# A change to a kernel

A Trainium2 kernel in Tile. Each change is traced through the code before it is run; then its result is given, and at the end why.

## The reference

~~~python
import numpy as np
def setup_inputs():
    m, k, n = 4096, 4096, 4096
    return {
        "a": np.random.randn(m, k).astype(np.float32),
        "b": np.random.randn(k, n).astype(np.float32),
        "bias": np.random.randn(n).astype(np.float32),
    }
def reference(a: np.ndarray, b: np.ndarray, bias: np.ndarray) -> np.ndarray:
    return np.tanh(np.matmul(a, b) + bias)
import numpy as _np_drawn
_drawn = setup_inputs
def setup_inputs():
    _np_drawn.random.seed(43460892)
    return _drawn()
~~~

## The kernel

This version passes the check below. Parts that the changes do not touch are left out, as marked.

~~~python
from contextlib import ExitStack
import concourse.bass as bass
import concourse.tile as tile
from concourse import mybir
from concourse._compat import with_exitstack
from concourse.bass import ds
P = 128
QP = 32
NB = 512
NCW = 2 * NB
T = 16
TB = 4
TP = T // 2
PLAIN = 3
WARM = 8
fp32 = mybir.dt.float32
fp16 = mybir.dt.float16
bf16 = mybir.dt.bfloat16
ADD = mybir.AluOpType.add
SUB = mybir.AluOpType.subtract
MUL = mybir.AluOpType.mult
TANH = mybir.ActivationFunctionType.Tanh
COPY = mybir.ActivationFunctionType.Copy
PRODUCTS = {
    0: ("m2", "s2", "b11"),
    2: ("m5", "s5", "b22"),
    4: ("m3", "a11", "d3"),
    5: ("m1", "s1", "d1"),
    6: ("m4", "a22", "d4"),
    8: ("m6", "s6", "e6"),
    10: ("m7", "s7", "e7"),
}
SLOTS = 7
LEAD = 3
FIRST = {0: 6, 2: 0, 4: 4, 5: 5, 6: 2, 8: 8, 10: 10}
LAST = (ds(0, 384), ds(384, 128))
TWICE = {1: ("m3", "m4"), 2: ("m3", "m4"), 3: ("m3", "m4")}
TWO = {"m3": ("a11", "d3", "c", 0), "m4": ("a22", "d4", "d", 1), "m6": ("s6", "e6", "w", None),
       "m2": ("s2", "b11", "z", None), "m5": ("s5", "b22", "d", None), "m7": ("s7", "e7", "d", None)}
STREAMED = (1,)
STREAM = ((1, 1), (0, 0), "d3", "d4", "d1", "e7", "e6")
FOUR = ((0, 0), "t1", (1, 0), "t2", "t3", (1, 1), "t4")
ADDED = {
    2: {("m2", "t3"): (-8, -4), ("m6", "t3"): (3, 6)},
    3: {("m2", "t3"): (-12, -10), ("m6", "t3"): (2, 5)},
}
STAGED = {2: (-6, -3, 0, 2, 5, 7), 3: (-8, -6, -4, 1, 4, 7)}
ASIDE = {2: (-9, -7, -5, -2, 4, 6), 3: (-12, -7, -10, -2, 6, 4)}
SAVED = {2: (-8, -5, -4, -2, -1, 1, 3, 5)}
SPARED = (1,)
S6_AT = 2
AWAY = {"m5": -14, "m7": -3}
FORMED = (10, 11, 12, 13), (15, 16, 17, 18)
AHEAD = (), ("a21", "a11")
KEPT_AT = {
    ("m5", "t1"): -7, ("m5", "t3"): -6, ("m5", "t2"): -1, ("m5", "t4"): 1,
    ("m7", "t1"): -4, ("m7", "t2"): 2, ("m7", "t3"): 3, ("m7", "t4"): 4,
}
FOURS = {2: 2, 3: 2}
CAST = {3: (-106, -103, -100, -97, -94, -91, -88, -85, -82, -79, -76, -73, -70, -67, -64, -61)}
BACK = {
    ("m4", "t3"): 5, ("m3", "t3"): 12, ("m7", "t3"): 1,
    ("b12", 0): 12, ("b12", 1): 12, ("b21", 0): 18, ("b21", 1): 18,
    ("b11", 0): 6, ("e6", 0): 2, ("e6", 1): 8, ("m5", "t3"): 12,
}
PLACE = {
    "m3": {"s2": 0, "s5": 1, "s1": 2, "s6": 3, "s7": 0},
    "m4": {"s2": 1, "s5": 2, "s1": 0, "s6": 3, "s7": 1},
    "m6": {"s2": 0, "s5": 2, "s1": 1, "s6": 3, "s7": 2},
}
OVER = {"e6": (0, 1), "e7": (1, 0)}
OVER_FOUR = {"t3": (0, 1)}
HALF = (ds(0, NB // 2), ds(NB // 2, NB // 2))
QUADS = ("a11", "a12", "a21", "a22")
SUMS = {
    "s2": ("a21", "a22", SUB), "s5": ("a12", "a11", SUB), "s1": ("a22", "a11", SUB),
    "s6": ("s2", "s1", ADD), "s7": ("s1", "s5", SUB),
}
ORDER = "ABCCBAABCCBAABCCBAABCCBA"
ROWS = {"A": (0, 1), "B": (2, 3), "C": (4, 5)}
CTILES = (("e7_2", "e6_2"), ("e7_3", "e6_3"))
# ... lines 82 to 89 left out
):
    nc = tc.nc
    M, K = a.shape
    K2, N = b.shape
    assert (M, K, K2, N) == (4096, 4096, 4096, 4096)
    NC = N // NCW
    NP = M // (2 * P)
    KQ = K // 4
    singles = ctx.enter_context(tc.tile_pool(name="singles", bufs=1))
    bops = ctx.enter_context(tc.tile_pool(name="bops", bufs=1))
    quads = ctx.enter_context(tc.tile_pool(name="quads", bufs=2))
    sums = ctx.enter_context(tc.tile_pool(name="sums", bufs=2))
    spare = ctx.enter_context(tc.tile_pool(name="spare", bufs=1))
    wide = ctx.enter_context(tc.tile_pool(name="wide", bufs=8))
    temps = ctx.enter_context(tc.tile_pool(name="temps", bufs=2))
    outs = ctx.enter_context(tc.tile_pool(name="outs", bufs=3))
    halves = ctx.enter_context(tc.tile_pool(name="halves", bufs=1))
    psum = ctx.enter_context(tc.tile_pool(name="psum", bufs=1, space=bass.MemoryType.PSUM))
    dram = ctx.enter_context(tc.tile_pool(name="dram", bufs=1, space=bass.MemoryType.DRAM))
    ctx.enter_context(tc.manual_schedule())
    def tt(out_, in0, in1, op):
        nc.vector.tensor_tensor(out=out_, in0=in0, in1=in1, op=op)
    zeros = singles.tile([P, NB // 2], fp16, name="zeros")
    idle = bops.tile([P, NB], fp16, name="idle", tag="d4_3")
    ident = singles.tile([P, P], fp16, name="ident")
    scratch = [dram.tile([P, 4, T, P], fp16, name=f"scratch_{i}") for i in range(NP)]
    def bank(n, s, what):
        two = items[n][2] is not None
        if what == "w":
            return banks[5 + 2 * (n % 2)]
        if what == "z":
            return banks[4 + 2 * (n % 2) + (s if two else 0)]
        return banks[(0 if what == "d" else 2) + (s if two else n % 2)]
    items = []
    for c in range(NC):
        order = list(range(NP)) if c % 2 == 0 else list(range(NP - 1, -1, -1))
        duo = tuple(order[:2])
        if c > 0:
            items += [(c, duo, 0, True), (c, duo, 1, True)]
        items += [(c, (i,), None, False) for i in order[2 if c else PLAIN:-2]]
        duo = tuple(reversed(order[-2:]))
# ... lines 131 to 157 left out
    def beginning(n):
        return begins.get(items[n][0], len(items))
    def by_two(n, what):
        return what in twos.get(n, ())
    def again(n):
        return items[n][3]
    def stays(n):
        return n + 2 < len(items) and items[n + 2][3]
    def natural(n):
        c, pairs, part, _ = items[n]
        return not again(n) and (c == 0 or (c == 1 and pairs[0] not in early))
    def kept(n):
        c, pairs, part, _ = items[n]
        return natural(n) and (c == 1 or pairs[0] in early)
    nat, aset = {}, {}
    def load_nat(n, r):
        c, pairs, part, _ = items[n]
        for u in range(2):
            if n < LEAD:
                tl = wide.tile([P, 4, KQ // 2], fp16, name="nat", tag="wide")
# ... lines 178 to 183 left out
            elif part is None:
                tl = wide.tile([P, 2, KQ], fp16, name="nat", tag="wide")
# ... lines 186 to 191 left out
            else:
                tl = wide.tile([P, 4, KQ // 2], fp16, name="nat", tag="wide")
# ... lines 194 to 200 left out
    def quad(n, name):
        if name not in aset[n]:
            pool, tag = (wide, "wide") if (n, name) in guests else (quads, name)
            aset[n][name] = pool.tile([P, T, P], fp16, name=name, tag=tag)
        return aset[n][name]
# ... lines 206 to 218 left out
    def turn(n, name, u):
        c, pairs, part, _ = items[n]
        r, h = int(name[1]) - 1, int(name[2]) - 1
        src = nat[n, r, u].rearrange("P mb (b h k) -> P mb b h k", h=2, k=TB * QP)[:, :, :, h, :]
        if part is None and n >= LEAD:
            dst = quad(n, name)[:, :, ds(u * 2 * QP, 2 * QP)]
        else:
            dst = quad(n, name)[:, ds(u * TP, TP), :]
        transpose(dst, src, h == 0 and not part and not (u and n < LEAD))
    def stored(n, name):
        c, pairs, part, _ = items[n]
        i = QUADS.index(name)
        if part is None:
            return [(quad(n, name), scratch[pairs[0]][:, i, :, :])]
        return [
            (quad(n, name)[:, ds(s * TP, TP), :], scratch[p][:, i, ds(part * TP, TP), :])
            for s, p in enumerate(pairs)
        ]
    def keep(n, name):
        if kept(n):
            for here, there in stored(n, name):
                nc.sync.dma_start(out=there, in_=here)
    def fetch(n, name):
        for here, there in stored(n, name):
            nc.sync.dma_start(out=here, in_=there)
    turns = [0]
    early_fetch = set()
    def new_sum(shape, dt, name, n=None):
        pool = sums
        if n is None or not (by_two(n, "m6") or by_two(n - 2, "m6") or n in fours or items[n][0] in FOURS and (not again(n) or items[n][2] in SPARED) and n < beginning(n)):
            turns[0] += 1
            pool = spare if turns[0] % 3 == 0 else sums
        return pool.tile(shape, dt, name=name, tag="sum")
    def by_four(x):
        return x if len(x.shape) == 4 else x.rearrange("p (a b) m -> p a b m", b=TB)
    def asum(n, name, half=None):
        s = aset[n]
        over = {"s2": "a21", "s5": "a12", "s6": "a21", "s7": "a12"}.get(name)
        if name == "s1" and n in fours:
            over = "a11"
# ... lines 259 to 275 left out
    side = bops.tile([P, TB, NCW], fp16, name="side", tag="side")
    def new_bop(name, blk):
        if blk == 0 and name in ("b11", "e6"):
            bop[name, blk] = side[:, :, ds(0 if name == "b11" else NB, NB)]
        else:
            bop[name, blk] = bops.tile([P, TB, NB], fp16, name=f"{name}_{blk}", tag=f"{name}_{blk}")
        return bop[name, blk]
    cast = {}
    def cast_b(c, blk, h, j):
        cast[c, blk, h, j] = dram.tile([P, TB, NB], fp16, name=f"cast_{c}_{blk}_{h}_{j}")
        load_b(cast[c, blk, h, j], c, blk, h, j)
    def load_b(dst, c, blk, h, j, nt=TB):
        there = cast.get((c, blk, h, j))
        if there is not None and there is not dst:
            nc.gpsimd.dma_start(out=dst, in_=there)
# ... lines 291 to 300 left out
    def load_raw(name, c, blk):
        raw[name, blk] = wide.tile([P, TB, NB], fp16, name=name, tag="wide")
        nt = TB // 2 if c == 2 and name == "b21" else TB
        load_b(raw[name, blk], c, blk, *((0, 1) if name == "b12" else (1, 0)), nt)
    def load_op(name, c, blk):
        load_b(new_bop(name, blk), c, blk, *((0, 0) if name == "b11" else (1, 1)))
    def bsum(name, blk):
        x, y, op = {
            "d3": ("b12", "b22", ADD), "d1": ("b11", "b22", SUB), "d4": ("b11", "b21", ADD),
            "e6": ("b11", "b12", ADD), "e7": ("b21", "b22", ADD),
        }[name]
        x, y = (bop[i, blk] if (i, blk) in bop else raw[i, blk] for i in (x, y))
        tt(new_bop(name, blk), x, y, op)
    bias_bc = singles.tile([P, NCW], fp32, name="bias_bc")
    def load_bias(c):
        nb = NB if c == NC - 1 else NCW
        for n0 in range(0, NCW, nb):
            src = bias[ds(c * NCW + n0, nb)]
            nc.sync.dma_start(
                out=bias_bc[:, ds(n0, nb)],
                in_=bass.AP(tensor=src.tensor, offset=src.offset, ap=[[0, P], *src.ap]),
            )
    def bias_parts():
        x = bops.tile([2 * QP, 2, NB], fp32, name="x", tag="d1_1")
        parts = bops.tile([2 * QP, 3, NB], bf16, name="parts", tag="d4_1")
        pick = bops.tile([2 * QP, 2, P], bf16, name="pick", tag="e6_1")
        nc.vector.memset(idle, 0.0)
        nc.vector.memset(ident, 1.0)
        nc.vector.memset(x[:, 0], 0.0)
        nc.sync.dma_start(out=x[::QP, 0], in_=bias[:NCW].rearrange("(j n) -> j n", n=NB))
        nc.vector.memset(pick, 0.0)
        for j in range(2):
            nc.vector.memset(pick[ds(j * QP, 1), j], 1.0)
        return x, parts, pick
    def split_bias(i, x, parts, pick):
        if i == 0:
            nc.vector.tensor_scalar(
                out=parts[:, 0], in0=x[:, 0], scalar1=3e38, scalar2=-3e38,
                op0=mybir.AluOpType.min, op1=mybir.AluOpType.max,
            )
            tt(x[:, 1], x[:, 0], parts[:, 0], SUB)
        else:
            nc.vector.tensor_copy(parts[:, 1], x[:, 1])
            tt(parts[:, 2], x[:, 1], parts[:, 1], SUB)
    def spread_bias(x, parts, pick):
        ps = [psum.tile([P, NB], fp32, name="spread", tag=f"ps_{4 + j}") for j in range(2)]
        for i in range(3):
            for j in range(2):
                nc.tensor.matmul(ps[j], pick[:, j], parts[:, i], start=i == 0, stop=i == 2)
        for j in range(2):
            nc.scalar.copy(bias_bc[:, ds(j * NB, NB)], ps[j])
    state, asides = {}, {}
    def last_product(n, left, right):
        c, (pair,), part, _ = items[n]
        st = state[n, 0]
        for to, half, queue in ((st["v"], LAST[0], nc.sync), (st["w"], LAST[1], nc.scalar)):
            for t in range(T):
                nc.tensor.matmul(
                    to[:, half], aset[n][left][:, t, :], bop[right, t // TB][:, t % TB, half],
                    start=False, stop=t == T - 1, skip_group_check=True,
                )
            o = new_out()
# ... lines 363 to 393 left out
    def store(o, pair, r, c, j):
        nc.sync.dma_start(
            out=out[ds((2 * pair + r) * P, P), ds(c * NCW + j * NB, NB)], in_=o
        )
    def new_out():
        return outs.tile([P, NB], fp32, name="o", tag="o")
    def result(src, *where):
        o = new_out()
        nc.scalar.activation(o, src, TANH)
        store(o, *where)
    def after(n, s, what, st):
# ... lines 405 to 407 left out
        if what == "m2":
# ... lines 409 to 411 left out
            if by_two(n, "m4") and n not in firsts:
                st["ds"] = temps.tile([P, NB], fp32, name="ds", tag="ds")
# ... lines 414 to 416 left out
            st["s"] = temps.tile([P, NB], fp32, name="s", tag="sc")
# ... lines 418 to 426 left out
        elif what == "m3":
            if last:
                st["cs"] = temps.tile([P, NB], fp32, name="cs", tag="sc")
# ... lines 430 to 433 left out
            else:
                asides[pair] = [
                    tl[:, i]
                    for tl in (wide.tile([P, 2, NB], fp32, name="aside", tag="wide") for _ in range(2))
# ... lines 438 to 454 left out
        elif what == "m4":
            if last:
                st["ds"] = temps.tile([P, NB], fp32, name="ds", tag="ds")
# ... lines 458 to 478 left out
    lefts, rights, away = [], {}, {}
    def new_right(what, *names):
        for name in names:
            rights[what, name] = wide.tile([P, TP, NB // 2], fp16, name="g", tag="wide")
    def new_lefts():
        lefts[:] = [
            tl[:, ds(i * TP, TP)]
            for tl in (wide.tile([P, T, P], fp16, name="h", tag="wide") for _ in range(2))
            for i in range(2)
        ]
    def quarter(what, r, j, i):
        return bop[TWO[what][1], 2 * r + i][:, :, HALF[j]]
    def part_of(form, i):
        return form[i] if isinstance(form, list) else form[:, ds(i * TB, TB)]
    def four_right(what, name, to, made=None):
        for i in range(2):
            here = part_of(to, i)
            of = part_of(made, i) if made is not None else None
            if name == "t1":
                tt(here, quarter(what, 0, 1, i), quarter(what, 0, 0, i), SUB)
            elif name == "t2":
                tt(here, of, quarter(what, 1, 1, i), ADD)
            elif name == "t3":
                tt(here, quarter(what, 0, 1, i), quarter(what, 1, 1, i), ADD)
            else:
                tt(here, quarter(what, 1, 0, i), of, SUB)
    def kept_form(what, name):
        if name == "t3":
            four_right(what, name, [quarter(what, 0, 1, i) for i in range(2)])
        else:
            four_right(what, name, rights[what, name], rights.get((what, {"t2": "t1", "t4": "t2"}.get(name))))
    def twice_right(what, name):
        x, y, op = {
            "d1": ((0, 0), (1, 1), SUB), "d4": ((0, 0), (1, 0), ADD), "d3": ((0, 1), (1, 1), ADD),
            "e6": ((0, 0), (0, 1), ADD), "e7": ((1, 0), (1, 1), ADD),
        }[name]
        over = OVER.get(name)
        for i in range(2):
            if (what, name) in rights:
                to = rights[what, name][:, ds(i * TB, TB)]
            else:
                to = quarter(what, *over, i)
            tt(to, quarter(what, *x, i), quarter(what, *y, i), op)
    def move(what, c, out_, *names):
        for name, (r, j) in (OVER_FOUR if c in FOURS else OVER).items():
            if names and name not in names:
                continue
            if out_:
                away[what, c, name] = dram.tile([P, TP, NB // 2], fp16, name=f"away_{what}_{c}_{name}")
            for i in range(2):
                there = away[what, c, name][:, ds(i * TB, TB)]
                here = quarter(what, r, j, i)
                nc.sync.dma_start(*(there, here) if out_ else (here, there))
    def twice_left(n, what, name):
        left = TWO[what][0]
        which = {
            "s2": ((1, 0), (1, 1)), "s5": ((0, 1), (0, 0)), "s1": ((1, 1), (0, 0)),
            "s6": ((1, 0), (0, 0)), "s7": ((0, 1), (1, 1)),
        }[name]
        x, y = (
            by_four(aset[(n, partner[n])[i]][left])[:, ds(h * TP // TB, TP // TB)] for i, h in which
        )
        tt(by_four(lefts[PLACE[what][name]]), x, y, SUB)
    def twice_clear(n, what):
        where = TWO[what][2]
        for i, j in ((n, 1), (partner[n], 0)):
            nc.scalar.copy(bank(i, 0, where)[:, HALF[j]], zeros)
    def twice(n, what, group):
# ... lines 547 to 549 left out
        def one(to, left, right):
            over = OVER.get(right, right)
            for t in range(TP):
                if isinstance(left, str):
                    at = lefts[PLACE[what][left]][:, t]
                else:
                    at = by_four(aset[left[0]][left_])[:, left[1] * TP // TB + t // TB, t % TB]
                if (what, right) in rights:
                    bt = rights[what, right][:, t]
                else:
                    bt = quarter(what, *over, t // TB)[:, t % TB]
                nc.tensor.matmul(
                    to, at, bt, start=False, stop=t == TP - 1, skip_group_check=True
                )
            if what == "m6":
# ... lines 565 to 571 left out
        if group == 0:
            x = halves.tile([P, NB // 2], fp32, name="x", tag="x")
# ... lines 574 to 578 left out
        elif group == 1:
# ... lines 580 to 583 left out
            x = halves.tile([P, NB // 2], fp32, name="x", tag="x")
# ... lines 585 to 589 left out
        if group in (2, 4):
            one(q[:, HALF[1]], "s6", "e6")
        if group in (2, 3) and what != "m6":
            twice_after(n, what)
# ... lines 594 to 603 left out
    def twice_after(n, what):
        c, (pair,), part, _ = items[n]
        st = state[n, 0]
        if what == "m3":
            st["cs"] = temps.tile([P, NB], fp32, name="cs", tag="sc")
# ... lines 609 to 619 left out
    def put_form(c, name):
        forms[c, name] = dram.tile([P, TP, NB // 2], fp16, name=f"form_{c}_{STREAM.index(name)}")
        for i in range(2):
            here = ds(i * TB, TB)
            if isinstance(name, tuple):
                nc.gpsimd.dma_start(out=forms[c, name][:, here], in_=quarter("m6", *name, i))
        if not isinstance(name, tuple):
            stage = rights["m6", name] = rights["m4", ("d1", "d4", "d3")[STREAM.index(name) % 3]]
            twice_right("m6", name)
            nc.gpsimd.dma_start(out=forms[c, name], in_=stage)
            del rights["m6", name]
    staged = {}
    def new_form(what, name):
        forms[what, name] = dram.tile(
            [P, TP, NB // 2], fp16, name=f"form_{what}_{(*FOUR, (0, 1)).index(name)}"
        )
    def put_four(what, name):
# ... lines 637 to 643 left out
        if name in ("t1", "t3"):
            staged.clear()
            staged[what, name] = spare.tile([P, TP, NB // 2], fp16, name="stage", tag="sum")
            four_right(what, name, staged[what, name])
        else:
            stage = staged.pop((what, {"t2": "t1", "t4": "t2"}[name]))
            staged[what, name] = stage
            four_right(what, name, stage, stage)
        nc.gpsimd.dma_start(out=forms[what, name], in_=staged[what, name])
    def put_sum(what, name, add):
        if not add:
            new_form(what, name)
        x, y = (0, 1), (1, 1)
        for i in range(2):
            nc.gpsimd.dma_start(
                out=forms[what, name][:, ds(i * TB, TB)], in_=quarter(what, *(y if add else x), i),
                accum_op=ADD if add else mybir.AluOpType.bypass,
            )
    def put_block(c, name, blk):
        blocks[c, name, blk] = dram.tile([P, TB, NB], fp16, name=f"block_{c}_{name}_{blk}")
        nc.gpsimd.dma_start(out=blocks[c, name, blk], in_=bop[name, blk])
    def begin(c):
        queue.extend((c, name) for n in streams[c] for name in STREAM)
        for i in range(4):
            pull()
    def pull():
        if queue:
            c, name = queue.pop(0)
            pulled[0] += 1
            i = pulled[0] % 4
            pool, tag = (bops, f"e6_{i}") if i else (spare, "sum")
            rights["m6", name] = pool.tile([P, TP, NB // 2], fp16, name="form", tag=tag)
            nc.gpsimd.dma_start(out=rights["m6", name], in_=forms[c, name])
    def bring_block(c, name, blk):
        if (c, name, blk) not in blocks:
            what = {"b11": "m2", "e6": "m6"}[name]
            r, i = divmod(blk, 2)
            to = new_bop(name, blk)
            for j in range(2):
                nc.gpsimd.dma_start(
                    out=to[:, :, HALF[j]], in_=forms[what, (r, j)][:, ds(i * TB, TB)]
                )
            return
        nc.gpsimd.dma_start(out=new_bop(name, blk), in_=blocks[c, name, blk])
    owner = {}
    free, held, placed, left_count, homes, returned = [], {}, {}, [0], {}, []
    def pull_four():
        if queue and free:
            what, name = queue.pop(0)
            tag = held[what, name] = free.pop(0)
            pool = spare if tag == "sum" else bops
            rights[what, name] = pool.tile([P, TP, NB // 2], fp16, name="form", tag=tag)
            nc.gpsimd.dma_start(out=rights[what, name], in_=forms[what, name])
    def let_go(what, name):
        tag = held.pop((what, name))
        if returned and not queue and tag != "sum":
            bring_block(returned[0], tag[:-2], int(tag[-1]))
        else:
            free.append(tag)
        pull_four()
    def half_of(n, what, h):
        return by_four(aset[n][TWO[what][0]])[:, ds(h * TP // TB, TP // TB)]
    def place_for(n, what, name):
        first = {"v3": "v1", "v4": "v2"}.get(name)
        if first and n in fours:
            k = next(i for i in range(4) if owner.get(i) == (what, first))
        else:
            k = left_count[0] % 4
            left_count[0] += 1
        owner[k] = what, name
        placed[what, name] = lefts[k]
        return lefts[k]
    def left(n, what, name):
        of = {"v2": "v1", "v4": "v2"}.get(name)
        if of:
            assert (what, of) in owner.values()
# ... lines 720 to 729 left out
    def pair_of(n, what):
        return [bank(i, 0, homes.get(what, TWO[what][2])) for i in (n, n + 1)]
    def between(n, what):
        if n not in fours:
            return bank(n, 0, "w")[:, HALF[TWO[what][3]]]
        i, where, half = {
            "m4": (n, "w", 0), "m3": (n + 1, "w", 0), "m2": (n, "w", 1), "m5": (n + 1, "w", 1),
            "m6": (n, "c", 0), "m7": (n + 1, "c", 0),
        }[what]
        return bank(i, 0, where)[:, HALF[half]]
    def multiply(n, what, to, left_, right):
        for t in range(TP):
# ... lines 742 to 744 left out
            else:
                at = half_of(n + left_[0], what, left_[1])[:, t // TB, t % TB]
            if (what, right) in rights:
                bt = part_of(rights[what, right], t // TB)[:, t % TB]
            else:
                bt = quarter(what, *OVER_FOUR.get(right, right), t // TB)[:, t % TB]
            nc.tensor.matmul(to, at, bt, start=False, stop=t == TP - 1, skip_group_check=True)
        if what in ("m2", "m6"):
            let_go(what, right)
    def third(src, spread=False):
        if spread:
            x = new_out()[:, ds(0, NB // 2)]
        else:
            x = halves.tile([P, NB // 2], fp32, name="x", tag="x")
        nc.scalar.copy(x, src)
        return x
    def group0(n, what):
        p, q = pair_of(n, what)
        multiply(n, what, p[:, HALF[0]], (0, 0), (0, 0))
        nc.scalar.copy(p[:, HALF[1]], p[:, HALF[0]])
        multiply(n, what, between(n, what), "v1", "t1")
    def group1(n, what, spread=False):
        p, q = pair_of(n, what)
        multiply(n, what, p[:, HALF[0]], (0, 1), (1, 0))
        multiply(n, what, p[:, HALF[1]], "v2", "t2")
        nc.scalar.copy(q[:, HALF[0]], p[:, HALF[1]])
        x = third(between(n, what), spread)
        return (
            lambda: tt(p[:, HALF[1]], p[:, HALF[1]], x, ADD),
            lambda: tt(q[:, HALF[1]], q[:, HALF[0]], x, ADD),
        )
    def single(n, what, *numbers):
        p, q = pair_of(n, what)
        for i in numbers:
            if i == 3:
                multiply(n, what, p[:, HALF[1]], "v4", (1, 1))
            else:
                multiply(n, what, q[:, HALF[0]], *(("v3", "t3") if i == 7 else ((1, 1), "t4")))
    adds = {}
    def twice_four(n, what, group):
# ... lines 785 to 789 left out
        elif group == 2:
            single(n, what, 7, 3)
            adds[what][1]()
            twice_after(n, what)
        else:
            single(n, what, 4)
            if what == "m4":
                twice_after(n + 1, what)
    def four_clear(n, what):
        seed(n, TWO[what][2], 0)
        seed(n, "w", TWO[what][3])
    def whole(n, left_, right, parts=None, anew=False, steps=range(T)):
        at = by_four(aset[n][left_])
        for to, half in parts or ((bank(n, 0, "z"), ds(0, NB)),):
            for t in steps:
                nc.tensor.matmul(
                    to[:, half], at[:, t // TB, t % TB], bop[right, t // TB][:, t % TB, half],
                    start=anew and t == 0, stop=t == T - 1, skip_group_check=True,
                )
    def resident(what, name):
        if what == "m7" and name in ("t1", "t2"):
            j = ("t1", "t2").index(name)
            rights[what, name] = [side[:, :, ds(j * NB + i * NB // 2, NB // 2)] for i in range(2)]
        elif name != "t3":
            pool, tag = (bops, "e6_1") if (what, name) == ("m5", "t2") else (
                (sums if what == "m5" else spare), "sum"
            )
            rights[what, name] = pool.tile([P, TP, NB // 2], fp16, name="form", tag=tag)
        kept_form(what, name)
    def resident_at(k):
        for form, at in KEPT_AT.items():
            if at == k:
                resident(*form)
    def seed(n, where, half):
        nc.scalar.copy(bank(n, 0, where)[:, HALF[half]], zeros)
    def give_back(c, step):
        for (name, part), at in BACK.items():
            if at == step:
                if name in ("m3", "m4", "m5", "m7"):
                    move(name, c, False, part)
                elif name in ("b12", "b21"):
                    load_raw(name, c + 1, part)
                else:
                    bring_block(c, name, part)
    left_over = []
    def more():
        while left_over:
            left_over.pop(0)()
    def four(n):
        c = items[n][0]
        p, q, m = n, n + 1, n + 2
        first, last = n == begins[c], m == len(items)
        leave = m not in fours and not last
        homes.update({"m5": "d", "m6": "w", "m7": "d"})
        pair = {i: items[i][1][0] for i in (p, q)}
        st = {i: state.setdefault((i, 0), {}) for i in (p, q)}
        def forms_at(k):
            if first:
                resident_at(k)
        def step(k):
            if leave:
                give_back(c, k)
        def one_whole(what, i, steps=range(T)):
            _, left_, right = next(v for v in PRODUCTS.values() if v[0] == what)
            at = "w" if what == "m6" else "z"
            whole(i, left_, right, ((bank(i, 0, at), ds(0, NB)),), what == "m6", steps)
        def store_half(o, i, r, j, queue):
            queue.dma_start(
                out=out[ds((2 * pair[i] + r) * P, P), ds(c * NCW + r * NB + HALF[j].start, HALF[j].size)],
                in_=o[:, HALF[j]],
            )
        def end(name, i, r, j):
            nc.scalar.activation(st[i][name], st[i][name], TANH)
            store(st[i][name], pair[i], r, c, j)
        def take_d(i):
            st[i]["ds"] = temps.tile([P, NB], fp32, name="ds", tag="ds")
            tt(st[i]["ds"], bank(i, 0, "d"), bias_bc[:, :NB], ADD)
        def take_c(i):
            st[i]["s"] = temps.tile([P, NB], fp32, name="s", tag="sc")
            tt(st[i]["s"], bank(i, 0, "c"), bias_bc[:, NB:], ADD)
        def take_m2(i):
            tt(st[i]["ds"], st[i]["ds"], bank(i, 0, "z"), ADD)
            result(st[i]["ds"], pair[i], 1, c, 0)
        def take_m5(i):
            st[i]["o"] = new_out()
            tt(st[i]["o"], st[i]["s"], bank(i, 0, "d"), ADD)
            end("o", i, 0, 1)
        def less_m5(i):
            tt(st[i]["ds"], st[i]["ds"], bank(i, 0, "d"), SUB)
        def take_m1(i):
            tt(st[i]["s"], st[i]["s"], bank(i, 0, "z"), SUB)
        def take_m6(i, anew=False):
            tt(st[i]["s"], st[i]["s"], bank(i, 0, "w"), ADD)
            if anew:
                seed(i, "w", 0)
            end("s", i, 1, 1)
        def take_m7(i, anew=False):
            tt(st[i]["ds"], st[i]["ds"], bank(i, 0, "z" if leave else "d"), SUB)
            if anew:
                seed(i, "d", 0)
            end("ds", i, 0, 0)
        def less_m1(i):
            tt(st[i]["ds"], st[i]["ds"], bank(i, 0, "z"), SUB)
        step(0)
        group0(n, "m4")
        more()
        left(n, "m4", "v2")
        group0(n, "m3")
        left(n, "m3", "v2")
        left(n, "m4", "v3")
        step(1)
        w, w2 = group1(n, "m4")
        left(n, "m3", "v3")
        left(n, "m4", "v4")
        forms_at(0)
        u, u2 = group1(n, "m3", True)
        step(2)
        single(n, "m4", 7)
        w2()
        left(n, "m3", "v4")
        single(n, "m3", 7)
        u2()
        forms_at(1)
        seed(p, "z", 0)
        seed(p, "w", 1)
        seed(q, "w", 1)
        single(n, "m4", 3)
        w()
        single(n, "m4", 4)
        step(5)
        for i in (p, q):
# ... lines 921 to 924 left out
        seed(p, "d", 0)
        single(n, "m3", 3)
        u()
        take_d(q)
        left(n, "m5", "v1")
        group0(n, "m2")
        left(n, "m2", "v2")
        take_c(p)
        single(n, "m3", 4)
        step(6)
        left(n, "m5", "v2")
        take_c(q)
        seed(p, "c", 0)
        group0(n, "m5")
        step(7)
        left(n, "m2", "v3")
        w, w2 = group1(n, "m2")
        left(n, "m5", "v3")
        left(n, "m2", "v4")
        forms_at(2)
        asum(p, "s1")
        if not last:
            fetch(m, "a22")
        u, u2 = group1(n, "m5", True)
        step(8)
        single(n, "m2", 7)
        w2()
        left(n, "m5", "v4")
        single(n, "m5", 7)
        u2()
        asum(p, "s6")
        seed(p, "w", 0)
        single(n, "m2", 3)
        w()
        single(n, "m2", 4)
        step(9)
        take_m2(p)
        asum(q, "s1")
        single(n, "m5", 3)
        if not last:
            fetch(m + 1, "a22")
        take_m2(q)
        asum(q, "s6")
        if not leave:
            left(n, "m6", "v1")
        u()
        take_m5(p)
        less_m5(p)
        seed(p, "d", 0)
        seed(q, "c", 0)
        asum(p, "s7")
        single(n, "m5", 4)
        step(10)
        one_whole("m1", p)
        take_m5(q)
        if leave:
            less_m5(q)
            asum(q, "s7")
            take_m1(p)
            if not last:
                fetch(m, "a11")
            for name in ("t1", "t2", "t4"):
                del rights["m5", name], rights["m7", name]
            step(11)
            one_whole("m1", q)
            take_m1(q)
            step(12)
            for i in (p, q):
                one_whole("m6", i)
                step(14 if i == p else 16)
                take_m6(i)
                one_whole("m7", i)
                if i == p:
                    fetch(m, "a21")
                    fetch(m, "a12")
                    asum(m, "s2")
                take_m7(i)
                step(15 if i == p else 17)
                if i == p:
# ... lines 1004 to 1011 left out
        asum(q, "s7")
        left(n, "m7", "v1")
        left(n, "m6", "v2")
        group0(n, "m6")
        less_m5(q)
        take_m1(p)
        if not last:
            fetch(m, "a11")
        left(n, "m7", "v2")
        one_whole("m1", q)
        left(n, "m6", "v3")
        less_m1(p)
        group0(n, "m7")
        left(n, "m7", "v3")
        w, w2 = group1(n, "m6")
        take_m1(q)
        if not last:
# ... lines 1029 to 1031 left out
        forms_at(3)
        u, u2 = group1(n, "m7", True)
        if not last:
            fetch(m, "a12")
        less_m1(q)
        left(n, "m7", "v4")
        if last:
            parts = {"m6": ("s", "w", ADD, 1.0, 1), "m7": ("ds", "d", SUB, -1.0, 0)}
            def first_half(what):
                name, at, op, scale, r = parts[what]
                o, here = st[q][name], bank(q, 0, at)
                tt(here[:, HALF[0]], here[:, HALF[0]], o[:, HALF[0]], op)
                tt(o[:, HALF[1]], o[:, HALF[1]], here[:, HALF[1]], op)
                nc.scalar.activation(o[:, HALF[1]], o[:, HALF[1]], TANH)
                store_half(o, q, r, 1, nc.sync)
            single(n, "m6", 3)
            w()
            take_m6(p)
            single(n, "m7", 3)
            u()
            take_m7(p)
            single(n, "m6", 7)
            w2()
            first_half("m6")
            single(n, "m7", 7)
            u2()
            first_half("m7")
            for what in ("m6", "m7"):
                name, at, op, scale, r = parts[what]
                single(n, what, 4)
                o = st[q][name]
                nc.scalar.activation(o[:, HALF[0]], bank(q, 0, at)[:, HALF[0]], TANH, scale=scale)
                store_half(o, q, r, 0, nc.sync if what == "m6" else nc.scalar)
            return
        single(n, "m6", 7)
        w2()
        single(n, "m7", 7)
        u2()
        forms_at(4)
        single(n, "m6", 3)
        w()
        take_m6(p, True)
        single(n, "m7", 3)
        u()
        take_m7(p, True)
        single(n, "m7", 4)
        fetch(m + 1, "a12")
        seed(p, "c", 0)
        left(m, "m4", "v1")
        single(n, "m6", 4)
        fetch(m + 1, "a21")
        take_m7(q)
        left(m, "m3", "v1")
        def close():
            take_m6(q, True)
        left_over.append(close)
    def take_d(n):
        st = state[n, 0]
        st["ds"] = temps.tile([P, NB], fp32, name="ds", tag="ds")
        nc.scalar.copy(st["ds"], st["d"])
    STAGES = [(w, f) for w in ("m2", "m6") for f in ("t1", "t2", "t4", "t3")]
    def begin_four(c):
        s0 = SLOTS * (begins[c] - 2)
        n = next(n for n in firsts if firsts[n] == c)
        at_slot(SLOTS * n + 4, take_d, n)
        added = ADDED.get(c, {})
        for stage, slots in added.items():
            for add, at in enumerate(slots):
                at_slot(s0 + at, put_sum, *stage, add)
        for at, stage in zip(
            STAGED[c] + ASIDE[c],
            [i for i in STAGES if i not in added] + [(w, f) for w in ("m2", "m6") for f in ((0, 0), (1, 0), (1, 1))],
        ):
            at_slot(s0 + at, put_four, *stage)
        saved = (*(("b11", blk) for blk in range(4)), *(("e6", blk) for blk in range(4)))
        for at, (name, blk) in zip(SAVED.get(c, ()), saved):
            at_slot(s0 + at, put_block, c, name, blk)
    def turn_over(c):
        m = begins[c]
        p, q = m - 2, m - 1
        left_count[0] = 0
        del free[:]
        def slot(at):
            for f, args in work.pop(SLOTS * p + at, ()):
                if f in (put_four, put_sum, put_block):
                    f(*args)
# ... lines 1118 to 1131 left out
        product(p, *PRODUCTS[8])
        single(p, "m4", 7)
        adds["m4"][1]()
        product(q, *PRODUCTS[2])
        resident_at(-7)
        single(p, "m4", 3)
        twice_after(p, "m4")
        twice_four(p, "m4", 3)
# ... lines 1140 to 1170 left out
    def lead_bias(n):
        nc.scalar.copy(bank(n, 0, "d"), bias_bc[:, :NB])
    def set_aside(st):
        st["zs"] = temps.tile([P, NB], fp32, name="zs", tag="sc")
        nc.scalar.copy(st["zs"], st["z"])
    def lead_add(n):
        c, (pair,), part, _ = items[n]
        st = state[n, 0]
        if n == 0:
            set_aside(st)
        tt(st["d"], st["d"], st["zs"], ADD)
        st["ds"] = temps.tile([P, NB], fp32, name="ds", tag="ds")
        nc.scalar.copy(st["ds"], st["d"])
    def lead_after(n, what, st):
# ... lines 1185 to 1190 left out
        elif what == "m3":
            st["cs"] = temps.tile([P, NB], fp32, name="cs", tag="sc")
            nc.scalar.copy(st["cs"], st["c"])
            result(st["d"], pair, 1, c, 0)
        elif what == "m1":
            st["v"] = st["c"]
            tt(st["v"], st["cs"], st["w"], SUB)
        elif what == "m5":
            o = new_out()
            tt(o, st["cs"], st["z"], ADD)
# ... lines 1201 to 1203 left out
        elif what == "m6":
            result(st["v"], pair, 1, c, 1)
        elif what == "m7":
            o = new_out()
            tt(o, st["ds"], st["w"], SUB)
# ... lines 1209 to 1211 left out
    def at_slot(slot, f, *args):
        work.setdefault(slot, []).append((f, args))
    def prepare(n):
# ... lines 1215 to 1218 left out
        elif natural(n):
            loads = {0: (-5, -4), 1: (4, 5), 2: (6, 7)}.get(n, (s0 - 7, s0 - 4))
            for r in (1, 0):
                at_slot(loads[1 - r], load_nat, n, r)
                if n == 1 and r:
                    at_slot(loads[0], store_ends, "A")
            turns = {
# ... lines 1226 to 1228 left out
                3: (("a22", (15, 15)), ("a21", (17, 17)), ("a11", (18, 18)), ("a12", (19, 19))),
            }.get(n, [(i, (s0 + x, s0 + y)) for i, (x, y) in {
                "a22": (0, 0), "a21": (2, 2), "a11": (3, 4), "a12": (5, 5)
            }.items()])
# ... lines 1233 to 1274 left out
        for name, at in sums_at.items():
# ... lines 1276 to 1282 left out
    def change(c, part, n):
        s0 = SLOTS * n
        blks = (2 * part, 2 * part + 1)
        for i, blk in enumerate(blks):
            at_slot(s0 + 1, load_op, "b11", c, blk)
            at_slot(s0 + 3, load_op, "b22", c, blk)
            at_slot(s0 + (4 if part else -3), load_raw, "b12", c, blk)
            at_slot(s0 + (8 if part else -2), load_raw, "b21", c, blk)
            s1 = s0 + 2 * part + i
            at_slot(s1 + 8, bsum, "d3", blk)
            at_slot(s1 + 9, bsum, "e6", blk)
            at_slot(s1 + 11, bsum, "d1", blk)
            at_slot(s1 + 12, bsum, "d4", blk)
            at_slot(s1 + 13, bsum, "e7", blk)
    mb = {}
    def opening_b(i, *js):
        for j in js or (0, 1):
            name = f"b{i % 2 + 1}{j + 1}"
            if i % 2 == j:
                load_op(name, 0, i // 2)
            else:
                load_raw(name, 0, i // 2)
    def right(kt, j):
        i, t = divmod(kt, TB)
        name = f"b{i % 2 + 1}{j + 1}"
        return (bop if i % 2 == j else raw)[name, i // 2][:, t, :]
    def down(m, j, k0, k1, fresh=False, stop=False):
        for kt in range(k0, k1):
            nc.tensor.matmul(
                mb[m % 4, j], aq[m, kt // T][:, kt % T, :], right(kt, j),
                start=fresh and kt == k0, stop=stop and kt == k1 - 1, skip_group_check=True,
            )
    aq = {}
    for h in range(2):
        for m in range(4):
            aq[m, h] = quads.tile([P, T, P], fp16, name=f"o{QUADS[m]}", tag=QUADS[m])
        for m in ROWS["C"]:
            aq[m, h] = bops.tile([P, T, P], fp16, name="ao", tag=CTILES[h][m - 4])
    rest = [(temps, "sc"), (temps, "ds"), (outs, "o"), (temps, "sc"), (temps, "ds"), (outs, "o"), (outs, "o")]
    taken = [0]
    def narrow(name):
        pool, tag = rest[taken[0] % len(rest)]
        taken[0] += 1
        return pool.tile([P, NB], fp32, name=name, tag=tag)
    spill = {}
    def put_aside(m, j):
        spill[m, j] = narrow("spill")
        nc.scalar.copy(spill[m, j], mb[m % 4, j])
    def bring_back(m, j):
        nc.scalar.copy(mb[m % 4, j], spill.pop((m, j)))
    def add_bias(m, aside):
        for j in range(2):
            to = spill[m, j] if aside else mb[m, j]
            tt(to, to, bias_bc[:, ds(j * NB, NB)], ADD)
    landed = {}
    def land(key, m, k0, nk, nrow=2):
        tl = new_sum([P, 4 * nrow, nk * QP], fp16, "land")
        for q in (0, 2, 1, 3):
            src = a[ds(m * P, nrow * P), ds(q * KQ + k0 * QP, nk * QP)]
            nc.gpsimd.dma_start(
                out=tl[ds(q * QP, QP)], in_=src.rearrange("(mb p) k -> p mb k", p=QP)
            )
        landed[key] = (tl, m, k0, nk)
    def turn_in(key, rows, k0=None, nk=None):
        tl, m0, l0, ln = landed[key]
        k0, nk = (l0, ln) if k0 is None else (k0, nk)
        for m in rows:
            src = tl[:, ds(4 * (m - m0), 4), ds((k0 - l0) * QP, nk * QP)]
            transpose(
                aq[m, k0 // T][:, ds(k0 % T, nk), :],
                src.rearrange("P mb (b k) -> P mb b k", k=min(nk, TB) * QP), k0 == 0,
            )
    def fill(n, w):
        ps = psum.tile([P, NB], fp32, name="warm", tag="ps_3")
        for i in range(n):
            nc.tensor.matmul(
                ps[:, ds(0, w)], idle[:, :P], idle[:, :w], start=i == 0, stop=i == n - 1
            )
    first = new_sum([P, 4, 4, TB * QP], fp16, "first")
    coarse = [bops.tile([P, 4, TB * QP], fp32, name="coarse", tag=t) for t in ("d3_1", "d3_2")]
    def load_first(m, queue, out_):
        src = a[ds(m * P, P), :].rearrange("p (q k) -> p q k", q=4)[:, :, ds(0, TB * QP)]
        queue.dma_start(out=out_, in_=src)
# ... lines 1366 to 1374 left out
    load_first(3, nc.gpsimd, first[:, 3])
    new_bop("b11", 0)
    raw["b12", 0] = side[:, :, ds(NB, NB)]
    for t in range(0, TB, 2):
# ... lines 1379 to 1387 left out
    def turn_first(m, copy):
        if m < 2:
            copy(first[:, m], coarse[m])
        if m == 0:
            split_bias(0, *bias_tiles)
        tp = psum.tile([P, TB, P], fp16, name="tp", tag=f"ps_{4 + m}")
        for t in range(TB):
            nc.tensor.transpose(tp[:, t, :], first[:, m, :].rearrange("P q (x t) -> P t (q x)", t=TB)[:, t], ident)
        for t in range(0, TB, 2):
            copy(aq[m, 0][:, ds(t, 2), :], tp[:, ds(t, 2), :])
# ... lines 1398 to 1409 left out
    for m in range(4):
        for j in range(2):
            mb[m, j] = psum.tile([P, NB], fp32, name=f"ps_{2 * m + j}", tag=f"ps_{2 * m + j}")
    banks = [mb[i] for i in ((3, 0), (0, 0), (2, 1), (1, 0), (2, 0), (0, 1), (3, 1), (1, 1))]
    ends = {}
    def end(m, j):
        if m in ROWS["C"]:
            if m not in ends:
                ends[m] = wide.tile([P, 2, NB], fp32, name="ends", tag="wide")
            o = ends[m][:, j]
        else:
            ends[m, j] = o = narrow("o") if m in ROWS["B"] or (m, j) == (0, 1) else new_out()
        nc.scalar.activation(o, mb[m % 4, j], TANH)
    def store_ends(g):
        for j in range(2):
            for m in reversed(ROWS[g]):
                nc.gpsimd.dma_start(
                    out=out[ds(m * P, P), ds(j * NB, NB)],
                    in_=ends[m][:, j] if g == "C" else ends[m, j],
                )
# ... lines 1430 to 1460 left out
    def last_visit(j):
        for m in ROWS["A"]:
            down(m, j, 7 * TB, 8 * TB, stop=True)
            end(m, j)
# ... lines 1465 to 1551 left out
    for c, slots in CAST.items():
        s0 = SLOTS * next(n for n in range(len(items)) if items[n][0] == c - 1)
        which = [(blk, h, j) for h, j in ((0, 1), (1, 0), (0, 0), (1, 1)) for blk in range(4)]
        for at, where in zip(slots, which):
# ... lines 1556 to 1569 left out
        for name, at in (("s2", 1), ("s5", 1), ("s1", 2), ("s6", 3), ("s7", 4)):
# ... lines 1571 to 1597 left out
    for slot in range(1 - len(ORDER), SLOTS * len(items)):
        if slot in handed:
# ... lines 1600 to 1621 left out
_INS = ['a', 'b', 'bias']
_OUTS = [((4096, 4096), 'float32')]
def kernel(**inputs):
# ... lines 1625 to 1631 left out
    for name in _INS:
# ... lines 1633 to 1636 left out
        args.append(nc.dram_tensor(f"in_{name}_dram", a.shape, _mybir.dt.from_np(a.dtype), kind="ExternalInput").ap())
    for i, (shape, dtype) in enumerate(_OUTS):
        dt = _mybir.dt.from_np(_np.dtype(dtype))
        args.append(nc.dram_tensor(f"out_{i}_dram", shape, dt, kind="ExternalOutput").ap())
# ... lines 1641 to 1646 left out
~~~

## The check

Each version is built for the chip and then run in the instruction-level simulator with its race detector on. The run must end, and the outputs must be finite and agree with the reference within bounds. A version can fail by a data race, a semaphore race, a deadlock, NaN or inf, wrong values, a read of memory that it has not written, or a refusal by the build. The simulator fills memory that was never written with NaN and refuses most reads of bytes that still belong to an earlier tile. Tile gives a tile its slot at its first write; tiles of one tag take their slots in the order in which the code first writes them, while other ready work may be reordered; a deadlock over slots is found when the kernel is built.

## Change 1, to the kernel above

~~~diff
--- before.py
+++ after.py
@@ -53,15 +53,15 @@
 FORMED = (10, 11, 12, 13), (15, 16, 17, 18)
 AHEAD = (), ("a21", "a11")
 KEPT_AT = {
-    ("m5", "t1"): -7, ("m5", "t3"): -6, ("m5", "t2"): -1, ("m5", "t4"): 1,
-    ("m7", "t1"): -4, ("m7", "t2"): 2, ("m7", "t3"): 3, ("m7", "t4"): 4,
+    ("m5", "t1"): -7, ("m5", "t3"): -6, ("m5", "t2"): -3, ("m5", "t4"): -2,
+    ("m7", "t1"): -4, ("m7", "t2"): 0, ("m7", "t3"): 2, ("m7", "t4"): 1,
 }
 FOURS = {2: 2, 3: 2}
 CAST = {3: (-106, -103, -100, -97, -94, -91, -88, -85, -82, -79, -76, -73, -70, -67, -64, -61)}
 BACK = {
     ("m4", "t3"): 5, ("m3", "t3"): 12, ("m7", "t3"): 1,
     ("b12", 0): 12, ("b12", 1): 12, ("b21", 0): 18, ("b21", 1): 18,
-    ("b11", 0): 6, ("e6", 0): 2, ("e6", 1): 8, ("m5", "t3"): 12,
+    ("b11", 0): 6, ("e6", 0): 2, ("e6", 1): 3, ("m5", "t3"): 12,
 }
 PLACE = {
     "m3": {"s2": 0, "s5": 1, "s1": 2, "s6": 3, "s7": 0},
@@ -811,9 +811,9 @@
             j = ("t1", "t2").index(name)
             rights[what, name] = [side[:, :, ds(j * NB + i * NB // 2, NB // 2)] for i in range(2)]
         elif name != "t3":
-            pool, tag = (bops, "e6_1") if (what, name) == ("m5", "t2") else (
-                (sums if what == "m5" else spare), "sum"
-            )
+            pool, tag = {
+                ("m7", "t4"): (bops, "e6_1"), ("m5", "t4"): (spare, "sum"),
+            }.get((what, name), (sums, "sum"))
             rights[what, name] = pool.tile([P, TP, NB // 2], fp16, name="form", tag=tag)
         kept_form(what, name)
     def resident_at(k):
@@ -1044,18 +1044,18 @@
                 tt(o[:, HALF[1]], o[:, HALF[1]], here[:, HALF[1]], op)
                 nc.scalar.activation(o[:, HALF[1]], o[:, HALF[1]], TANH)
                 store_half(o, q, r, 1, nc.sync)
+            single(n, "m6", 7)
+            w2()
+            first_half("m6")
+            single(n, "m7", 7)
+            u2()
+            first_half("m7")
             single(n, "m6", 3)
             w()
             take_m6(p)
             single(n, "m7", 3)
             u()
             take_m7(p)
-            single(n, "m6", 7)
-            w2()
-            first_half("m6")
-            single(n, "m7", 7)
-            u2()
-            first_half("m7")
             for what in ("m6", "m7"):
                 name, at, op, scale, r = parts[what]
                 single(n, what, 4)
@@ -1068,12 +1068,12 @@
         single(n, "m7", 7)
         u2()
         forms_at(4)
+        single(n, "m7", 3)
+        u()
+        take_m7(p, True)
         single(n, "m6", 3)
         w()
         take_m6(p, True)
-        single(n, "m7", 3)
-        u()
-        take_m7(p, True)
         single(n, "m7", 4)
         fetch(m + 1, "a12")
         seed(p, "c", 0)
~~~

### Trace

1. The diff in order.
- `KEPT_AT` moves m5's `t2` and `t4` to -3 and -2, and m7's `t2`, `t3`, `t4` to 0, 2, 1.
- `BACK` moves `("e6", 1)` from step 8 to step 3. It touches tag `e6_1`.
- `resident` puts m5's `t1` and `t2` in `sums`, m5's `t4` in `spare`, and m7's `t4` in `e6_1`.
- The last four computes products 7 of m6 and m7 and `first_half` before products 3.
- The other tail of `four` finishes m7's product 3 before m6's.

2. Do the m5 forms still have their inputs? `t1` is made at -7 and `t3` at -6 over quarter (0, 1). `t2` at -3 is `of + quarter(1, 1)` and `t4` at -2 is `quarter(1, 0) - of`. Neither reads (0, 1), and each follows its base. Arithmetic closes. The calls of `resident_at` for -3 and -2 lie in left-out lines of `turn_over`.

3. Do the m7 forms? `t1` is at -4, `t2` at 0, `t4` at 1 and `t3` at 2. Only `t3` overwrites (0, 1), after `t1` has read it. `forms_at(0)`, `forms_at(1)` and `forms_at(2)` are printed, in that order, before `group1(n, "m7", True)` reads `t2`. Closed.

4. Size: every form is [128, 8, 256] fp16, 4096 bytes per partition. `e6_1` holds [128, 4, 512] fp16, also 4096. No slot grows through this change.

5. Slots of tag "sum": m5's `t1` and `t2` now hold both buffers of `sums` from -3, and `t4` holds `spare` from -2. Would a later pulled form want `spare`? `pull_four` can take it if "sum" is in `free`. The filling of `free` is partly left out in `turn_over`, so this stays open.

6. Reordered tail, last four: product 7 writes `q[:, HALF[0]]`. Then `w2` forms q's half 1 from q's half 0 plus `x`, and `first_half` reads both halves. Product 4 accumulates into q's half 0 afterwards, as needed. Product 3 touches `p[:, HALF[1]]` alone. `x` of m6 is in `halves`, that of m7 in `outs`, and no `new_out` comes between `u2` and `u`. The values are the same.

7. Reordered tail, other fours: `take_m7(p, True)` reads p's "d" bank, then seeds it. m6's product 3 goes to p's "w" bank. m7's product 4 goes to q's "d" bank. The m6 forms are still used in the order `t3`, (1, 1), `t4`. Closed.

8. When does e6's block 1 come back? `give_back(c, k)` acts only where `at == step`, and `step(k)` calls it only when `leave`. The printed calls are 0, 1, 2, then 5, 6, 7, 8, 9, 10, 11, 12, 14 to 17. The code between `step(2)` and `step(5)` is printed without a gap and holds neither 3 nor 4. Old value 8 matches `step(8)`; new value 3 matches no printed call.

9. Could a left-out line call it? Lines 921 to 924 follow `step(5)` under `for i in (p, q):`. `take_d(p)` and `left(n, "m2", "v1")` are needed before `group0(n, "m2")` and are printed nowhere else in `four`, so they probably take part of those four lines. Lines 1004 to 1011 come after `one_whole("m6", p)` has been issued, too late for that read. `let_go` brings a block back only for a tag in `held`, and m7's `t4` is never entered there.

10. What follows without the call? For c = 2 the first four has `bop["e6", 1]` in tag `e6_1`, one buffer. `forms_at(1)` allocates m7's `t4` in that tag and writes it. The last four of c = 2 has `leave` true and runs `one_whole("m6", i)`: `whole` reads `bop[right, t // TB]`, so t = 0..3 reads block 0, t = 4..7 reads block 1, and t = 12..15 reads block 3. Block 0 was renewed at `step(2)`. Block 1 would still name the old tile.

11. That old tile then has a reader later in program order than the first write of `t4`. The slot cannot be released before that reader. The reader stands behind m7's product 4, which reads `t4`. So `t4` waits for the old tile's last read, and that read waits behind `t4`: a cycle over one slot. It does not depend on timing.

12. Weighing: the reordered products and the form arithmetic hold. The `spare` and `sums` occupancy could give a similar cycle but is unseen. The first fault met is the missing `step(3)`, subject to the four unseen lines. The forecast is a deadlock over slot `e6_1`, found while the kernel is built.

Verdict before the run: it deadlocks (chance of passing: 32 in 100).

### Result

The version deadlocked.

~~~text
DeadlockException: Deadlock detected!
Tile a22_7692 (needed by I-7693, InstDMACopy from kernel.py::243) is waiting for a slot of tag 'a22' (without tag= or offset=, a tile's tag is its name) of pool 'quads' (bufs=2); all of that tag's slots are held by a22_7362, a22_7364.
Tile form_7571 (needed by I-7572, InstTensorTensor from kernel.py::111) is waiting for a slot of tag 'e6_1' of pool 'bops' (bufs=1); all of that tag's slots are held by e6_1_6440.
Tile form_7629 (needed by I-7630, InstDMACopy from kernel.py::696) is waiting for a slot of tag 'b11_2' of pool 'bops' (bufs=1); all of that tag's slots are held by form_7276.
If the tiles on a line above must be live at the same time, raise bufs= for their tag or give some of them another tag.
  line 1641, in kernel: with _tile.TileContext(nc) as tc:
~~~

## Trying a fix

Steps 8, 10 and 11 found this. Tag `e6_1` is held by e6_1_6440, e6's old block 1, while form_7571, m7's `t4`, waits for I-7572. A repair needs a called step; 5 suffices, since the leaving four never multiplies m7's forms.

~~~diff
--- before.py
+++ after.py
@@ -62,5 +62,5 @@
     ("m4", "t3"): 5, ("m3", "t3"): 12, ("m7", "t3"): 1,
     ("b12", 0): 12, ("b12", 1): 12, ("b21", 0): 18, ("b21", 1): 18,
-    ("b11", 0): 6, ("e6", 0): 2, ("e6", 1): 3, ("m5", "t3"): 12,
+    ("b11", 0): 6, ("e6", 0): 2, ("e6", 1): 5, ("m5", "t3"): 12,
 }
 PLACE = {
~~~

The printed `step(5)` now renews e6's block 1 before `one_whole("m6", i)` reads it. Tile 6440 then ends with its earlier readers, and `t4` ends with product 4 of the preceding four, so neither waits on the other. The waits for `a22` and `b11_2` are likely consequences. The risk is the one left open in step 5: m5's `t4` now holds `spare`, which a pulled form may also want. That could surface as a second deadlock. Chance of passing: 72 in 100.

The patched version passed the check.

The run, in the build and the simulator and not on a chip, confirms that a called step ends the deadlock. The patch cures the fault, and gives up nothing that ran, since step 3 is never called and 5 is still earlier than the old 8; no other printed `BACK` value needs mending. "form_7571, m7's `t4`, waits for I-7572" is false: I-7572 needs the tile. "neither waits on the other" is false: `t4` still waits for the old block's readers. "never multiplies m7's forms" needs a return, likely in lines 1004 to 1011; the printed `del rights["m5", name], rights["m7", name]` for `t1`, `t2` and `t4` supports it.

## Why change 1 failed

A tile keeps its slot until every accessor traced on it has finished, and a single-buffer tag gives its guest nothing else. That rule is Tile's.

In the passing kernel `e6_1` held m5's `t2`, and the value 8 met `step(8)`, after m5's `group1` had read it. `give_back` therefore put a new tile under `bop["e6", 1]` before m6 read that name, so the old tile had no reader behind its guest.

On a chip. The build stops while the instructions are being ordered, so no program exists and nothing reaches a chip.

The trace in hindsight. Steps 8, 10 and 11 decided it and hold. Recounted: a form is 8 x 256 x 2 = 4096 bytes, and block 1 serves t = 4 to 7.

Step 2 left the calls at -3 and -2 to the unseen part of `turn_over`. Step 5 left the filling of `free` open, and step 9 guessed at part of the four lines after `step(5)`. The result bears out that nothing unseen renewed block 1 in time. The patched version keeps the `sums` and `spare` placement, so the doubt of step 5 is no fault there.

To carry over. When a table entry that hands a single-buffer tag back is moved to another step, check that the new number is one the code actually passes to the equality test. Then check that every later read of that name finds the new tile rather than the one whose slot a guest now needs.
